# A change to a kernel

A Trainium2 kernel in raw Bass. Each change is traced through the code before it is run; then its result is given, and at the end why.

## The inputs

From the reference program:

~~~python
D_MODEL = 1024
BATCH = 1
SEQ = 256
DEPTH = 1
CTX_LEN = 256
GRID_W = 64
A_HEADS = 4
A_DK = 128
A_DV = 128
A_KW = A_HEADS * A_DK
A_VW = A_HEADS * A_DV
A_CHUNK = 64
B_WIDTH = 512
HYENA_ORDER = 2
HYENA_SHORT = 3
HYENA_EMB = 33
HYENA_BANDS = (HYENA_EMB - 1) // 2
HYENA_FFN = 64
HYENA_FAST_DECAY = 0.3
HYENA_SLOW_DECAY = 1.5
HYENA_TARGET = 1e-2
HYENA_SHIFT = 0.05
HYENA_L1_EPS = 1e-6
D_FF = 2816
N_MOD = 9
RMS_EPS = 1e-6
COL_V = 0
COL_FFW = COL_V + A_VW
COL_FBW = COL_FFW + A_KW
COL_Q = COL_FBW + A_KW
COL_G = COL_Q + A_KW
COL_HY = COL_G + A_VW
COL_MERGE = COL_HY + 3 * B_WIDTH
IN_COLS = COL_MERGE + 2 * D_MODEL
DEPTH_2 = 2
Q_BLOCK = 128
RET_CHUNK = 128
NORM_EPS = 1e-6
DIFF_HEADS = 4
DIFF_HEAD_DIM = 64
DIFF_V_DIM = 2 * DIFF_HEAD_DIM
DIFF_WIDTH = DIFF_HEADS * DIFF_V_DIM
PARTIAL_ROT_DIM = DIFF_HEAD_DIM // 4
PARTIAL_ROPE_THETA = 500000.0
RET_HEADS = 4
RET_KEY_DIM = 128
RET_VAL_DIM = 128
RET_WIDTH = RET_HEADS * RET_VAL_DIM
RET_ROPE_THETA = 10000.0
def setup_inputs(seed=0):
    out = dict(first_inputs(seed))
    for name, value in second_inputs(seed + 1).items():
        if name != "x":
            out[name + "_2"] = value
    return out
def setup_inputs(seed=0):
    import zlib
    import numpy as np
    out = dict(_drawn_inputs(seed))
    spreads = {}
    factors = {'ctx': 7.348,
     'c_ctx': 5.254,
     'hgrn_lb_logits': 8.0,
     'hyena_conv_b': 5.967,
     'hyena_freq1': 4.463,
     'hyena_freq2': 6.006,
     'diff_q_norm_2': 8.0,
     'diff_k_norm_2': 8.0,
     'diff_lam_q2_2': 8.0,
     'diff_subln_2': 5.293,
     'ret_group_norm_2': 7.334,
     'gqa_q_norm_2': 8.0,
     'gqa_k_norm_2': 8.0}
    for name, (base, spread) in spreads.items():
        noise = np.random.default_rng([zlib.crc32(name.encode()), seed]).standard_normal(out[name].shape)
        drawn = base * np.exp(spread * noise) if base else spread * noise
        out[name] = __import__('jax').numpy.asarray(drawn.astype(out[name].dtype))
    for name, factor in factors.items():
        out[name] = (out[name] * factor).astype(out[name].dtype)
    return out
~~~

## The kernel

This version passes the check below. Parts that the changes do not touch are left out, as marked.

~~~python
import math
from contextlib import ExitStack
import numpy as np
import concourse.bass as bass
from concourse import mybir
F32 = mybir.dt.float32
F32R = mybir.dt.float32r
U8 = mybir.dt.uint8
ALU = mybir.AluOpType
ACT = mybir.ActivationFunctionType
AX = mybir.AxisListType.X
ds = bass.ds
P = 128
T = 256
TT = T // P
D = 1024
KD = D // P
# ... lines 18 to 21 left out
PANEL = 2048
COLS = PANEL // KD
ROWK = PANEL // D
# ... lines 25 to 37 left out
N_UP, N_DOWN, N_BR, N_OUT = DFF // P, DFF // (P * ROWK), 512 // (P * ROWK), D // (P * ROWK)
# ... lines 39 to 41 left out
G_WIN = G_DOWN1 + N_DOWN
G_PA = G_WIN + N_WIN
# ... lines 44 to 48 left out
N_PROJ, N_MIN, N_MOUT = 30, MLP // COLS, MLP // (P * ROWK)
O_BR = N_PROJ
O_OUT = O_BR + 3 * N_BR
O_MIN = O_OUT + N_OUT
O_MOUT = O_MIN + N_MIN
# ... lines 54 to 64 left out
R_LAYER = R_DOWN2 + N_DOWN
RO_BR = 0
RO_OUT = RO_BR + 3 * N_BR
RO_MOUT = RO_OUT + N_OUT
# ... lines 69 to 126 left out
        first = (p // h) % 2 == 0
# ... lines 128 to 181 left out
def build(nc, stream, xT, ctxT, vec1, vec2, lbrow, hyw, mats, tabs, masks, posemb, hyc, window, zT, spectra, out):
    with ExitStack() as ctx:
# ... lines 184 to 188 left out
        whi, wlo = (sb(n, [P, 2, PANEL], F32R) for n in ("whi", "wlo"))
        xparts = sb("xparts", [P, 2, KD, 2 * T], F32R)
        xhi, xlo = (xparts[:, n] for n in range(2))
# ... lines 192 to 194 left out
        bigf = big[:].rearrange("p c t -> p (c t)")
# ... lines 196 to 208 left out
        ps = ctx.enter_context(nc.psum_tensor("ps", [P, 8, 512], F32))
# ... lines 210 to 245 left out
        S = W(3072, TT, HEADS, T)
# ... lines 247 to 334 left out
        K_ORDER = (4, 5, 6, 7, 0, 1, 2, 3)
        XHALVES = ((4, 5), (6, 7), (0, 1), (2, 3))
        squares_of = [bigf[:, 8192 + n * 2048:8192 + (n + 1) * 2048].rearrange("p (b t) -> p b t", t=2 * T) for n in range(2)]
        N_FIRST = 8
# ... lines 339 to 353 left out
        ADDED_AT, FOLDED_AT = (1, 2, 4, 7), (3, 5, 6)
# ... lines 355 to 358 left out
        per = {}
# ... lines 360 to 364 left out
        hi_done = sem("hi_done")
        act_whi = lsem("act_whi", 2 * len(ACT_HIGH))
        lo_done = sem("lo_done")
        hi_used = sem("hi_used")
# ... lines 369 to 427 left out
        dve_chain, act_chain = sem("dve_chain"), sem("act_chain")
# ... lines 429 to 434 left out
        h_set = sem("h_set")
        sums_out = lsem("sums_out", 12)
        sq_done, sum_done, rstd_done = lsem("sq_done", 8), lsem("sum_done", 2), lsem("rstd_done", 2)
        norm_scaled, norm_hi, norm_lo = lsem("norm_scaled", 16), lsem("norm_hi", 16), lsem("norm_lo", 16)
# ... lines 439 to 481 left out
        def at(s, l, c, base=0):
# ... lines 483 to 586 left out
        def _(pool):
            pool.wait_ge(const_set, 3)
            FIRST = 16
            def high(g, s, turn, n=PANEL):
                if isinstance(g, int) and g == G_UP1:
                    pool.wait_ge(up0_in, 16)
                    panel = first_up
                else:
                    pool.wait_ge(landed[s], (turn + 1) * 16)
                    panel = landing[:, s]
                if not isinstance(g, int) or g >= N_LEAD + 2:
                    pool.wait_ge(hi_used, g - (N_LEAD + 1))
                    pool.wait_ge(lo_done, g - (N_LEAD + 1))
                hi = whi[:, s % 2]
                pool.tensor_tensor(hi[:, 0:FIRST], panel[:, 0:FIRST], ones[:, 0:FIRST], ALU.mult)
                half = n // 2
                pool.tensor_scalar(hi[:, FIRST:half], panel[:, FIRST:half], 1.0, 0.0, ALU.mult, ALU.add).then_inc(hi_done, 1)
                pool.tensor_scalar(hi[:, half:n], panel[:, half:n], 1.0, 0.0, ALU.mult, ALU.add).then_inc(hi_done, 1)
# ... lines 605 to 619 left out
            begin, end = G_WIN + N_FIRST + 6, G_PA + 1
            whole = begin // UNROLL
            with pool.Fori(N_LEAD // UNROLL + 1, whole) as i:
                for j in range(UNROLL):
                    high(i * UNROLL + j, j, i)
            for g in range(whole * UNROLL, begin):
                high(g, g % SLOTS, g // SLOTS)
            block_products(0)
            high(begin, begin % SLOTS, begin // SLOTS)
            pool.wait_ge(xq_done, 2)
            pool.tensor_tensor(both_keys, flatc(KF[0], 4), flatc(KF[1], 4), ALU.add).then_inc(keys_summed, 1)
            high(begin + 1, (begin + 1) % SLOTS, (begin + 1) // SLOTS)
            block_products(1)
            for g in range(begin + 2, end):
                if g - G_WIN not in WIN_HIGH:
                    high(g, g % SLOTS, g // SLOTS)
            def highs(begin, end):
                whole = -(-begin // UNROLL)
                for g in range(begin, whole * UNROLL):
                    high(g, g % SLOTS, g // SLOTS)
                with pool.Fori(whole, end // UNROLL) as i:
                    for j in range(UNROLL):
                        high(i * UNROLL + j, j, i)
                for g in range(end - end % UNROLL, end):
                    high(g, g % SLOTS, g // SLOTS)
            highs(end, G_UP2 + UP2_HIGH[0])
# ... lines 646 to 654 left out
        def _(dve):
# ... lines 656 to 658 left out
            def step(ins):
                count[0] += 1
                ins.then_inc(dve_chain, 1)
                dve.wait_ge(dve_chain, count[0])
            def lstep(ins):
                link[1] += 1
                ins.then_inc(dve_link, 1)
                dve.wait_ge(dve_link, at(dve_link, link[0], link[1]))
            passed = [0]
            def low_half(g, s, h2_, made=None, c0=None):
                def part(x):
                    return x[:, h2_ * (PANEL // 2):(h2_ + 1) * (PANEL // 2)] if c0 is None else half_panel(x, h2_, c0)
                if made is None:
                    dve.wait_ge(hi_done, 2 * g - (2 * N_LEAD - 1 + passed[0]) + h2_)
                else:
                    dve.wait_ge(act_whi, made + h2_ + 1)
                if h2_ == 0 and (not isinstance(g, int) or g >= N_LEAD + 2):
                    dve.wait_ge(panel_used, g - 1)
                panel = first_up if isinstance(g, int) and g == G_UP1 else landing[:, s]
                ins = v.tensor_tensor(part(wlo[:, s % 2]), part(panel), part(whi[:, s % 2]).bitcast(F32), ALU.subtract)
                if h2_:
# ... lines 680 to 685 stand in the diff
            def low_stage(first, n, last=True):
                panel_loop(dve, first, n if last else n - 1, lambda i, g, s: low(g + 1, (s + 1) % SLOTS))
            def part_low(src, r, r_phase, t):
                dve.wait_ge(act_hi, r + 1)
                v.tensor_tensor(alo[:, r_phase % 2, :, 0:t], src, ahi[:, r_phase % 2, :, 0:t].bitcast(F32),
                                ALU.subtract).then_inc(act_lo, 1)
            def row_stage(first, n, src, r0, r_phase, t, last=True, begun=False, add_low=None, out0=0):
# ... lines 693 to 695 left out
                def body(i, g, s):
# ... lines 697 to 701 left out
                    low(g + 1, (s + 1) % SLOTS)
                    part_low(src(i + 1), r0 + (i + 1), r_phase + (s - phase) % UNROLL + 1, t)
                    if summed:
                        dve.wait_ge(sums_out, out0 + 2)
# ... lines 706 to 708 left out
                if last:
                    low(g0 + n, (phase + n) % SLOTS)
                return g0 + n
            def norm_step(k, n, src, gain, shift, dst0):
                tmp = bigf[:, 4096:4096 + KD * T].rearrange("p (k t) -> p k t", t=T)
# ... lines 714 to 718 left out
                if k >= 1:
                    j = k - 1
                    dve.wait_ge(norm_hi, n * KD + k)
                    hi = xhi[:, j, dst0:dst0 + T].bitcast(F32)
                    lo = xlo[:, j, dst0:dst0 + T]
                    v.scalar_tensor_tensor(lo, tmp[:, j], shift(j), hi, ALU.add, ALU.subtract).then_inc(norm_lo, 1)
# ... lines 725 to 727 left out
            def fold_pair(b, sq, *parts):
                for n in parts:
                    dve.wait_ge(sq_done, sq(b, n))
                    x = first_squares[n][:, 2 * b * T:2 * (b + 1) * T].rearrange("p (k t) -> p k t", t=T)
                    last = v.tensor_tensor(x[:, 0], x[:, 0], x[:, 1], ALU.add)
                last.then_inc(h_set, 1)
            def residual(out0, end, add, behind_first=lambda: None, between=lambda b: None):
                for b in range(4):
                    between(b)
                    if b < 3:
                        dve.wait_ge(sums_out, out0 + (b + 1))
                    else:
                        dve.wait_ge(panel_used, end)
                    add(b)
                    if b == 0:
                        behind_first()
            def boundary(j, out0, end, add, g, s, made=None):
                gain = boundary_gain(j)
                def lows(b):
                    for k in XHALVES[b]:
# ... lines 748 to 762 stand in the diff
                    step(v.tensor_tensor(sq[:, 0], sq[:, 0], sq[:, 2], ALU.add))
                    last = v.tensor_tensor(sq[:, 0, 0:T], sq[:, 0, 0:T], sq[:, 0, T:], ALU.add)
                last.then_inc(folded, 1)
            v.memset(ones[:], 1.0).then_inc(const_set, 1)
# ... lines 767 to 772 left out
            def mcolumn(n, who):
                return lambda k: mcol[:, 8 * n + k, who:who + 1]
# ... lines 775 to 824 left out
            def dot(d):
# ... lines 826 to 842 left out
                v.tensor_tensor(dot_sum[:, n], p[:, 0:COLS], p[:, COLS:2 * COLS], ALU.add).then_inc(dot_done, 1)
# ... lines 844 to 862 left out
            def first_scales(p):
# ... lines 864 to 866 left out
                for k in (2 * p, 2 * p + 1):
                    for n in range(2):
                        part = first_norm[:, k, n]
                        v.tensor_scalar(part, part, gcol(n)(k), mcolumn(0, n)(k), ALU.mult, ALU.add).then_inc(norm_scaled, 1)
            def first_lows(p):
                for j in (2 * p, 2 * p + 1):
                    dve.wait_ge(norm_hi, 2 * j + 2)
                    v.tensor_tensor(xlo[:, j], first_norm[:, j].rearrange("p n t -> p (n t)"), xhi[:, j].bitcast(F32),
                                    ALU.subtract).then_inc(norm_lo, 2)
            dve.wait_ge(vec_in, 16)
            dve.wait_ge(x_in, 32)
            for b in range(4):
# ... lines 879 to 882 left out
                last.then_inc(h_set, 1)
# ... lines 884 to 902 left out
            low_half(G_UP1, G_UP1 % SLOTS, 1)
            sine_argument(1)
            def beside_up1(i):
# ... lines 906 to 921 left out
                for d in DOTS_IN.get(i, ()):
# ... lines 923 to 930 left out
            for i in range(N_UP):
                g = G_UP1 + i
                low(g + 1, (g + 1) % SLOTS)
# ... lines 934 to 940 left out
            def up_stage(g0, which, t, last=True):
                def body(i, g, s):
                    low(g + 1, (s + 1) % SLOTS, up2_made(i + 1) if isinstance(i, int) else None)
# ... lines 944 to 955 left out
            dve.wait_ge(hid_done, KFF)
            row_stage(G_DOWN1, N_DOWN, hid_src(2 * T), R_DOWN1, R_DOWN1, 2 * T, begun=True)
            def down1(b):
                for n, x in ((0, h), (1, hc)):
# ... lines 960 to 966 stand in the diff
                    fold_pair(b - 2, lambda c, n: 8 + 2 * c + 1 + n, 0, 1)
                if b == 3:
                    fold_pair(2, lambda c, n: 8 + 2 * c + 1 + n, 0, 1)
            residual(0, G_DOWN1 + N_DOWN, down1, between=fold_down1)
            norm(2, h, gcol(2), mcolumn(3, 0), 0)
            norm(3, hc, gcol(3), mcolumn(3, 1), T)
            def win(i):
                low(G_WIN + i + 1, (G_WIN + i + 1) % SLOTS, win_made(i + 1))
            def bound_differences():
                dve.wait_ge(norm_lo, 4 * KD)
# ... lines 977 to 1090 left out
            for o in range(2):
# ... lines 1092 to 1106 left out
                if o == 1:
                    part_low(chunk_src(Q0)(0), R_PA, R_PA, T)
                    low(G_PA + 1, (G_PA + 1) % SLOTS)
# ... lines 1110 to 1126 left out
            low(G_PB, G_PB % SLOTS)
# ... lines 1128 to 1143 left out
            def mixed_low(i):
                low(G_OUT1 + i, (G_OUT1 + i) % SLOTS)
# ... lines 1146 to 1158 left out
            def scaled_add(col, b0):
                def add(b):
                    for k in (2 * b, 2 * b + 1):
                        last = v.scalar_tensor_tensor(h[:, k], ps[:, b0 + b, (k % 2) * T:(k % 2 + 1) * T], col(k), h[:, k],
                                                      ALU.mult, ALU.add)
                        if b == 3 or k % 2:
                            last.then_inc(h_set, 1)
# ... lines 1166 to 1174 stand in the diff
                norm_step(k, 4, h, gcol(4), mcolumn(6, 0), 0)
                if k == KD - 2:
                    low_half(G_UP2, G_UP2 % SLOTS, 1)
            dve.wait_ge(v2all_in, 16)
            v.tensor_tensor(gains[:, 0], m1("final", 0, KD), m2(0, "attn_norm", 0, KD), ALU.mult).then_inc(final_set, 1)
            up_stage(G_UP2, 1, T)
            dve.wait_ge(hid_done, 2 * KFF)
            def down2_part(b, half):
                for k in XHALVES[b]:
# ... lines 1184 to 1188 left out
            row_stage(G_DOWN2, N_DOWN, hid_src(T), R_DOWN2, R_DOWN2, T, begun=True, last=False, add_low=lambda b: down2_part(b, 1), out0=9)
# ... lines 1190 to 1192 left out
            for l in range(LAYERS):
                link[0], link[1] = l, 0
                def low_next(i, *halves):
                    j = i + 1
                    made = layer_made(l, j)
                    for h2_ in halves or (0, 1):
                        low_half(layer_panel(l, j)[0], (G_LAYER + j) % SLOTS, h2_, made, GROUP_COLS.get(j))
# ... lines 1200 to 1378 left out
                def gated_last(b):
                    if b < 3:
                        dve.wait_ge(sums_out, at(sums_out, l, b + 1, base=15))
# ... lines 1382 to 1412 left out
                end = layer_panel(l, O_OUT + N_OUT)[0]
# ... lines 1414 to 1459 left out
                end = row_stage(layer_panel(l, O_MOUT), N_MOUT, chunk_src(0), rl + RO_MOUT, R_LAYER + RO_MOUT, T,
                                last=False, begun=True, add_low=lambda b: add_half(b, 1), out0=at(sums_out, l, 6, base=15))
                dve.wait_ge(low_added, at(low_added, l, 3, base=3))
                if l < LAYERS - 1:
                    boundary(2 * l + 2, at(sums_out, l, 9, base=15), end, lambda b: add_half(b, 0).then_inc(res_done, 1),
                             end, layer_panel(l, O_MOUT + N_MOUT)[1] % SLOTS)
                else:
                    residual(at(sums_out, l, 9, base=15), end, lambda b: add_half(b, 0).then_inc(layer_done, 1))
                assert link[1] == per["dve_link"], link[1]
        @block.scalar
        def _(act):
# ... lines 1471 to 1473 left out
            def step(ins):
                count[0] += 1
                ins.then_inc(act_chain, 1)
                act.wait_ge(act_chain, count[0])
            def lstep(ins):
                link[1] += 1
                ins.then_inc(act_link, 1)
# ... lines 1481 to 1486 left out
            def squares(n, src, b):
                sq = bigf[:, (n % 2) * 2048:(n % 2) * 2048 + 2048].rearrange("p (k t) -> p k t", t=T)
                a.activation(sq[:, 2 * b:2 * b + 2], src[:, 2 * b:2 * b + 2], ACT.Square).then_inc(sq_done, 1)
            def norm_rms(n, bank):
                act.wait_ge(sum_done, n + 1)
                rms(rstd[:, n % 2], ps[:, bank, 0:T], D, 0, step).then_inc(rstd_done, 1)
            def boundary(j):
                gain = boundary_gain(j)
                def high(b):
                    act.wait_ge(res_done, 4 * j + b + 1)
                    for k in XHALVES[b]:
                        a.activation(xhi[:, k, 0:T], h[:, k], ACT.Identity, scale=gain(k)).then_inc(norm_hi, 1)
                def square(b):
# ... lines 1500 to 1505 left out
                    last.then_inc(sq_done, 1)
# ... lines 1507 to 1526 left out
            def norm_high(k, n, shift, dst0):
                tmp = bigf[:, 4096:4096 + KD * T].rearrange("p (k t) -> p k t", t=T)
                act.wait_ge(norm_scaled, n * KD + k + 1)
                a.activation(xhi[:, k, dst0:dst0 + T], tmp[:, k], ACT.Identity, bias=shift(k)).then_inc(norm_hi, 1)
            def norm_parts(n, shift, dst0):
                for k in range(KD):
                    norm_high(k, n, shift, dst0)
            def mcolumn(n, who):
                return lambda k: mcol[:, 8 * n + k, who:who + 1]
# ... lines 1536 to 1565 left out
            def weights_high(g, s, c0=None):
                half = PANEL // 2
                act.wait_ge(landed[s], (g // SLOTS + 1) * 16)
                act.wait_ge(hi_used, g - (N_LEAD + 1))
# ... lines 1570 to 1604 left out
            def mod_copy(i):
# ... lines 1606 to 1609 left out
                a.activation(mrow[:, turn_at(i) % 2], ps[:, mod_bank(i) if i < DOT_GROUP else 5, 0:COLS], ACT.Identity
                             ).then_inc(mod_copied, 1)
            def pair_copy(p):
                act.wait_ge(panel_used, 2 * (p + 1))
                a.activation(mrow[:, p % 2], ps[:, mod_bank(p), 0:COLS], ACT.Identity).then_inc(mod_copied, 1)
            def first_high_of(k):
                act.wait_ge(norm_scaled, 2 * k + 2)
                a.activation(xhi[:, k], first_norm[:, k].rearrange("p n t -> p (n t)"), ACT.Identity).then_inc(norm_hi, 2)
            act.wait_ge(const_set, 3)
            for b in range(4):
                act.wait_ge(h_set, b + 1)
                squares(0, h, b)
            act.wait_ge(ctx_in, 16)
            for b in range(4):
                squares(1, hc, b)
            log_exp()
            norm_rms(0, 2)
            norm_rms(1, 3)
# ... lines 1628 to 1661 left out
            act.dma_start(ws[:, 4096:6144], lbrow).then_inc(mixer_in, 16)
            act.dma_start(mask_in, masks).then_inc(mixer_in, 16)
            act.dma_start(dft.rearrange("p u f -> p (u f)"), hyc[:, 0:1024]).then_inc(mixer_in, 16)
            act.wait_ge(kf_out[0], 64)
            act.wait_ge(kf_out[1], 64)
# ... lines 1667 to 1680 stand in the diff
                two = ps[:, i % 4 if i < N_FIRST else 4 + i % 2].rearrange("p (u n) -> p u n", n=COLS)
                ctx_two = ps[:, 4 + i % 2].rearrange("p (u n) -> p u n", n=COLS)
                if i < 2:
                    a.activation(Vx[:, :, i * COLS:(i + 1) * COLS], two, ACT.Identity)
                    last = a.activation(Vc[:, :, i * COLS:(i + 1) * COLS], ctx_two, ACT.Identity)
                elif i < 6:
                    d, half = divmod(i - 2, 2)
                    a.activation(chunks(KF[d] + 2 * half, 2), two, ACT.Sigmoid)
                    last = a.activation(sc[d][:, :, half * COLS:(half + 1) * COLS], ctx_two, ACT.Sigmoid)
# ... lines 1690 to 1713 left out
            for n, hh in enumerate(UP):
# ... lines 1715 to 1718 left out
                a.activation(key_row.rearrange("p (b u s) -> p b u s", u=2, s=hh),
                             woven(bigf[:, KF[0] * T:], 0, HEADS * TT * P, hh), ACT.Identity).then_inc(row_set, 1)
# ... lines 1721 to 1740 left out
            a.activation(EMf[0], ps[:, 4:6].rearrange("p b t -> p (b t)"), ACT.Square).then_inc(osq_done, 1)
# ... lines 1742 to 1758 left out
            row_stage(G_PA, N_BR, chunk_src(Q0), R_PA, T)
            act.wait_ge(z_done, 4)
            act.dma_start(tab, tabs).then_inc(tab_in, 16)
            row_stage(G_PB, N_BR, chunk_src(ZC[0]), R_PB, T)
# ... lines 1763 to 1772 stand in the diff
            up_stage(G_UP2, 1, T)
            row_stage(G_DOWN2, N_DOWN, hid_src(T), R_DOWN2, T, hid_ready(1), begun=True)
            log_exp()
            act.wait_ge(final_set, 1)
            boundary(0)
            for l in range(LAYERS):
# ... lines 1779 to 1788 left out
                def projected(i):
# ... lines 1790 to 1793 left out
                    two = ps[:, VALUE_BANKS[i]].rearrange("p (u n) -> p u n", n=COLS)
                    dst, k = dests[i]
                    for u in range(TT):
# ... lines 1797 to 1802 left out
                        last = a.activation(dst[:, u, k * COLS:(k + 1) * COLS], two[:, u], ACT.Identity,
# ... lines 1804 to 1819 left out
                def head_square(n):
                    act.wait_ge(proj_out, at(proj_out, l, (7, 9, 11, 12)[n] - N_VALUES))
                    c, w = ROPES[n][:2]
                    a.activation(nsq[:, 0:w], chunks(c, w), ACT.Square).then_inc(rp_sq, 1)
# ... lines 1824 to 1886 left out
                for n in range(PAIRS):
# ... lines 1888 to 1901 left out
                    if n == 12:
                        a.activation(squares_c, chunks(RQ, 4), ACT.Square).then_inc(gn_sq, 1)
                    if n == 13:
                        act.wait_ge(gn_sum, at(gn_sum, l, 1))
                        rms(nrot, ps[:, 4:6].rearrange("p b (c t) -> p (b c) t", t=T), P, 1, lstep).then_inc(gn_rs, 1)
                        act.wait_ge(x_free, at(x_free, l, 1, base=2))
# ... lines 1908 to 1920 left out
                    if n == 9:
                        act.wait_ge(pv_out, at(pv_out, l, 4))
                        a.activation(squares_c, chunks(DQ, 4), ACT.Square).then_inc(sub_sq, 1)
# ... lines 1924 to 1967 left out
        def _(pe):
            mm = nc.tensor.matmul
            passed = [0]
            def highs_in(g, made=None):
                if made is None:
                    pe.wait_ge(hi_done, 2 * g - (2 * (N_LEAD - 1) + passed[0]))
                else:
                    pe.wait_ge(act_whi, made + 2)
# ... lines 1976 to 1978 left out
            def one_pass(w, x, s, job, first=False, last=False, ks=range(KD)):
                outs, x0, n, token, c0 = job
                for k in ks:
                    for c, (out, opens) in enumerate(outs):
                        if token:
                            a, b = x[:, k, x0 + c * P:x0 + (c + 1) * P], w[:, s % 2, k * COLS:k * COLS + n]
                        else:
                            w0 = k * COLS + c0 + c * P
                            a, b = w[:, s % 2, w0:w0 + P], x[:, k, x0:x0 + n]
                        ins = mm(out, a, b, start=first and opens and k == ks[0], stop=last and k == ks[-1],
                                 skip_group_check=True)
                return ins
            def panel(g, s, *jobs, within=None, behind=None, made=None):
# ... lines 1992 to 1996 left out
                last.then_inc(hi_used, 1)
# ... lines 1998 to 2005 left out
            def halves_apart(b0, half):
                return [(ps[:, b0 + c, half * T:(half + 1) * T], half == 0) for c in range(2)]
            def wide_panel(g, s, b0):
# ... lines 2009 to 2014 left out
                last.then_inc(hi_used, 1)
                lows_in(g)
                return one_pass(wlo, xhi, s, feature(halves_apart(b0, 0), 0, T), last=True)
            def feature(outs, x0, t, c0=0):
                return outs, x0, t, False, c0
            def token(outs, x0, n):
                return outs, x0, n, True, 0
            def row_panel(g, s, row, r, outs, t, first, last, made=None, order=range(KD), free=None):
                def one(w, x, opens_all, ends):
                    for k in range(ROWK):
                        for j in order:
# ... lines 2026 to 2029 left out
                            ins = mm(out, w[:, s % 2, c], x[:, r % 2, k, 0:t], start=opens_all and opens and k == 0,
                                     stop=ends and k == ROWK - 1, skip_group_check=True)
                    return ins
                highs_in(g, made)
                pe.wait_ge(act_hi, row + 1)
                one(whi, ahi, first, False)
                pe.wait_ge(act_lo, row + 1)
                one(whi, alo, False, False).then_inc(hi_used, 1)
                lows_in(g)
                return one(wlo, ahi, False, last)
            def row_panel_by_banks(g, s, row, r, outs, t, first, beside=None, order=range(KD), ahead=None, made=None):
                highs_in(g, made)
                lows_in(g)
                pe.wait_ge(act_lo, row + 1)
                for n, j in enumerate(order):
# ... lines 2045 to 2047 left out
                    for k in range(ROWK):
                        w = slice(k * D + j * P, k * D + (j + 1) * P)
                        hi, lo, a, b = whi[:, s % 2, w], wlo[:, s % 2, w], ahi[:, r % 2, k, 0:t], alo[:, r % 2, k, 0:t]
                        mm(out, hi, a, start=first and opens and k == 0, stop=False, skip_group_check=True)
                        ins = mm(out, hi, b, start=False, stop=False, skip_group_check=True)
                        if n == KD - 1 and k == ROWK - 1:
                            ins.then_inc(hi_used, 1)
                        ins = mm(out, lo, a, start=False, stop=k == ROWK - 1, skip_group_check=True)
                    if n % 2 and n < KD - 1:
                        ins.then_inc(sums_out, 1)
                    if beside is not None and j in (5, 6):
                        beside(j - 5)
                return ins
            def row_panel_wide(g, s, row, r, first, free=None, made=None):
                highs_in(g, made)
                pe.wait_ge(act_lo, row + 1)
                for j in K_ORDER:
                    if free is not None:
                        free(j)
                    for k in range(ROWK):
                        ins = mm(ps[:, j].rearrange("p (n t) -> p n t", t=T), whi[:, s % 2, k * D + j * P:k * D + (j + 1) * P],
                                 xparts[:, :, r % 2 * ROWK + k, 0:T], start=first and k == 0, stop=False, skip_group_check=True)
                ins.then_inc(hi_used, 1)
                lows_in(g)
                for j in K_ORDER:
                    for k in range(ROWK):
# ... lines 2074 to 2092 stand in the diff
                    if k < KD:
                        pe.wait_ge(norm_hi, base + k + 1)
                        for i in range(2):
                            if k == 0:
                                highs_in_once(g0 + i)
                            one_pass(whi, xhi, (g0 + i) % UNROLL, jobs[i], ks=(k,), first=k == 0)
                    if k:
                        pe.wait_ge(norm_lo, base + k)
                        for i in range(2):
                            last[i] = one_pass(whi, xlo, (g0 + i) % UNROLL, jobs_lo[i], ks=(k - 1,))
# ... lines 2103 to 2113 left out
            def last_panel(g, s, outs, t, beside=None, behind=None, outs_lo=None, made=None):
                job, halves = feature(outs, 0, t), (range(KD // 2), range(KD // 2, KD))
                job_lo = feature(outs_lo or outs, 0, t)
                highs_in(g, made)
                one_pass(whi, xhi, s, job, ks=halves[0], first=True)
                one_pass(whi, xlo, s, job_lo, ks=halves[0])
                lows_in(g)
                one_pass(wlo, xhi, s, job, ks=halves[0]).then_inc(x_free, 1)
                if beside is not None:
                    beside()
                one_pass(whi, xhi, s, job, ks=halves[1])
                one_pass(whi, xlo, s, job_lo, ks=halves[1]).then_inc(hi_used, 1)
                if behind is not None:
                    behind()
                return one_pass(wlo, xhi, s, job, ks=halves[1], last=True)
            def opened_all(outs):
                return [(out, True) for out in outs]
            def opened(outs):
                return [(out, c == 0) for c, out in enumerate(outs)]
            def sums(b0, t=T):
                if t == T:
                    return [(ps[:, b0 + j // 2, (j % 2) * T:(j % 2 + 1) * T], j % 2 == 0) for j in range(KD)]
                return [(ps[:, j, 0:t], True) for j in range(KD)]
            def row_stage(first, n, r0, r_phase, outs, t, by_banks=False, between=lambda: None, beside=None, order=range(KD), made=lambda i: None, free=None,
                          open_order=range(KD)):
                g0, phase = first if isinstance(first, tuple) else (first, first)
                def one(i, g, s, begins, ends):
                    r = r_phase + (s - phase) % UNROLL
                    if by_banks and ends:
                        last = row_panel_by_banks(g, s, r0 + i, r, outs, t, begins, beside, order, made=made(i))
                    else:
                        last = row_panel(g, s, r0 + i, r, outs, t, begins, ends, made(i), open_order if begins else range(KD),
# ... lines 2146 to 2152 left out
            def wide_row_stage(first, n, r0, r_phase, free, lows, made=None):
# ... lines 2154 to 2157 left out
                row_panel_wide(g0, phase % UNROLL, r0, r_phase, True, free, made).then_inc(panel_used, 1)
                nxt = (g0 + 1, phase + 1) if isinstance(first, tuple) else g0 + 1
                panel_loop(pe, nxt, n - 3, lambda i, g, s: one(i + 1, g, s))
                for x in (1, 2):
                    def ahead(m):
                        if x == 1 and m == 4:
                            pe.wait_ge(low_added, lows + 1)
                        if x == 2 and m in (0, 2):
                            pe.wait_ge(low_added, lows + 2 + m // 2)
# ... lines 2167 to 2169 left out
            def norm_sum(n, bank, b, sq, folds, apart=False):
                if b < 3:
                    pe.wait_ge(h_set, folds + FOLDED_AT[b])
                else:
                    pe.wait_ge(sq_done, sq)
                for k in (2 * b, 2 * b + 1)[:1 if b < 3 else 2]:
                    if apart and k % 2:
                        pe.wait_ge(sq_done, sq + 1)
                    x = bigf[:, (n % 2) * 2048 + k * T:(n % 2) * 2048 + (k + 1) * T]
                    last = mm(ps[:, bank, 0:T], ones[:], x, start=k == 0, stop=k == KD - 1, skip_group_check=True)
                if b == 3:
                    last.then_inc(sum_done, 1)
            def up_stage(g0, which, t, base=None):
                if base is not None:
                    high, low = ([feature(halves_apart(2 * i, x), 0, t) for i in range(2)] for x in range(2))
                    for last in two_streamed(g0, base, high, low):
                        last.then_inc(hi_used, 1)
                    for i in range(2):
                        lows_in(g0 + i)
                        one_pass(wlo, xhi, (g0 + i) % UNROLL, high[i], last=True).then_inc(panel_used, 1)
# ... lines 2190 to 2201 left out
            def halves_of(b):
                return [ps[:, b, 0:T], ps[:, b, T:2 * T]]
# ... lines 2204 to 2305 left out
            def first_sum(n):
                pe.wait_ge(const_set, 3)
                for b in range(4):
                    pe.wait_ge(sq_done, 4 * n + b + 1)
# ... lines 2310 to 2313 left out
            def first_pass(p, s, job, lo):
                if lo:
                    pe.wait_ge(norm_lo, 2 * (2 * p + 2))
                else:
                    pe.wait_ge(norm_hi, 2 * (2 * p + 2))
# ... lines 2319 to 2321 left out
            def first_panel(g, s):
                job = feature(opened_all(up_out(0)), 0, 2 * T)
# ... lines 2324 to 2334 left out
                first_pass(0, s, job, False)
                lead(5)
                first_pass(0, s, job, True)
                turn_pair(2)
                lead(6)
                first_pass(1, s, job, False)
                lead(7)
                turn_pair(3)
                first_pass(1, s, job, True)
                first_pass(2, s, job, False)
                first_pass(2, s, job, True)
                filter_layer(1)
                first_pass(3, s, job, False)
                first_pass(3, s, job, True).then_inc(hi_used, 1)
                lows_in(g)
                return one_pass(wlo, xhi, s, job, last=True)
            for i in range(N_UP):
# ... lines 2352 to 2358 left out
                else:
                    last = panel(g, s, feature(opened_all(up_out(i)), 0, 2 * T))
# ... lines 2361 to 2372 left out
                    tap_sums(o)
                    spectrum(o, KF_ORDER[0:3])
                if o < 2 and t == 3:
                    spectrum(o, KF_ORDER[3:])
            pe.wait_ge(hid_done, KFF - 1)
            pe.wait_ge(small_in, 32)
# ... lines 2379 to 2384 stand in the diff
                if j == 2:
# ... lines 2386 to 2393 stand in the diff
                    pe.wait_ge(win_out, i - 3 if i < N_FIRST else i - 1)
                bank = i % 4 if i < N_FIRST else 4 + i % 2
                if i >= 6:
                    last = panel(g, s, feature(opened(halves_of(bank)), 0, T), made=win_made(i))
                else:
                    if i >= 2:
                        pe.wait_ge(win_out, i - 1)
                    both = token(opened(halves_of(4 + i % 2)), T, COLS)
                    last = panel(g, s, both, feature(opened(halves_of(bank)), 0, T))
                last.then_inc(panel_used, 1)
            tokens_in = [token(opened(halves_of(i)), 0, COLS) for i in range(2)]
            context_in = [token(opened(halves_of(4 + i)), T, COLS) for i in range(2)]
            two_streamed(G_WIN, 2 * KD, tokens_in, tokens_in)
            for last in two_streamed(G_WIN, 3 * KD, context_in, context_in):
                last.then_inc(hi_used, 1)
            for i in range(2):
                g = G_WIN + i
                lows_in(g)
                one_pass(wlo, xhi, g % UNROLL, tokens_in[i], last=True)
                one_pass(wlo, xhi, g % UNROLL, context_in[i], last=True).then_inc(panel_used, 1)
            for i in range(2, N_FIRST):
                win(i)
            for d, order in enumerate(("after", "before")):
# ... lines 2417 to 2423 left out
                mm(ps[:, far], mt(order), lgc[:, far], start=True, stop=True)
                mm(ps[:, near], mt(order), lgc[:, near], start=True, stop=False)
# ... lines 2426 to 2479 left out
            for o in range(2):
# ... lines 2481 to 2501 left out
                if o == 0:
# ... lines 2503 to 2507 left out
                    for g in range(HEADS):
                        last = mm(halves_of(6 + g // 2)[g % 2], ones[:], EMf[0][:, g * T:(g + 1) * T], start=True, stop=True)
# ... lines 2510 to 2527 left out
                def inverse(m, c):
                    f = (Pf, Pi)[m // 2][:, m % 2, c * P:(c + 1) * P]
                    return mm(halves_of(6 + c // 2)[c % 2], f, idft[:, m], start=m == 0 and c % 2 == 0, stop=m == 3,
# ... lines 2531 to 2537 left out
                    for m in (2, 3):
                        for c in (2 * b, 2 * b + 1):
                            last = inverse(m, c)
                    last.then_inc(y_mm, 1)
# ... lines 2542 to 2551 stand in the diff
                if j in (0, 2):
                    pe.wait_ge(up_summed, N_UP - 1 + j // 2)
            wide_row_stage(G_DOWN2, N_DOWN, R_DOWN2, R_DOWN2, up2_free, 0, up2_made(N_UP))
            for l in range(LAYERS):
# ... lines 2556 to 2562 left out
                    mm(ps[:, 2, 0:2], ones[:], scol[:, 32:34], start=True, stop=True).then_inc(lam_mm, 1)
                def proj(i):
                    if 4 <= i < N_VALUES + 2:
                        pe.wait_ge(value_out, at(value_out, l, i - 3 if i < 6 else i - 1))
                    elif i >= N_VALUES + 2:
# ... lines 2568 to 2574 stand in the diff
                        last = panel(g, s, token(opened(halves_of(j)), 0, COLS),
                                     within=turn_rstd if l == 0 and i == 3 else None,
                                     behind=(lambda: boundary_sums(0)) if l == 0 and i == 2 else None)
                    elif i < N_PROJ - 1:
                        last = panel(g, s, feature(opened(halves_of(j)), 0, T), made=layer_made(l, i))
                    else:
                        last = last_panel(g, s, opened(halves_of(j)), T)
                    last.then_inc(panel_used, 1)
                def head_sums(n):
                    c, w = ROPES[n][:2]
                    pe.wait_ge(rp_sq, at(rp_sq, l, n + 1))
                    for x in range(w):
                        last = mm(halves_of(2 + x // 2)[x % 2], mt("block64"), nsq[:, x], start=True, stop=True)
# ... lines 2588 to 2698 left out
                def branch_opening():
                    off = N_BR
                    outs = [(halves_of(BRANCH_BANKS[1][j // 2])[j % 2], j % 2 == 0) for j in range(KD)]
                    g, s, row = layer_panel(l, O_BR + off)[0], (G_LAYER + O_BR + off) % UNROLL, rl + RO_BR + off
                    r = (R_LAYER + RO_BR + off) % 2
                    def part(w, x, js, opens_all=False, ends=False):
                        for k in range(ROWK):
                            for j in js:
                                last = mm(outs[j][0], w[:, s % 2, k * D + j * P:k * D + (j + 1) * P], x[:, r, k, 0:T],
                                          start=opens_all and outs[j][1] and k == 0, stop=ends and k == ROWK - 1,
# ... lines 2709 to 2712 left out
                    part(whi, ahi, range(4), opens_all=True)
                    attend(7)
                    part(whi, ahi, (4, 5), opens_all=True)
                    pe.wait_ge(act_lo, row + 1)
                    part(whi, alo, range(6))
                    pe.wait_ge(pv_out, at(pv_out, l, 8))
                    part(whi, ahi, (6, 7), opens_all=True)
                    part(whi, alo, (6, 7)).then_inc(hi_used, 1)
                    lows_in(g)
                    part(wlo, ahi, range(KD)).then_inc(panel_used, 1)
# ... lines 2723 to 2727 left out
                outs = [(halves_of(OUT_BANKS[j // 2])[j % 2], j % 2 == 0) for j in range(KD)]
                row_stage(layer_panel(l, O_OUT), N_OUT, rl + RO_OUT, R_LAYER + RO_OUT, outs, T, by_banks=True, order=K_ORDER,
                          made=lambda i: layer_made(l, O_OUT + i))
                mfirst = layer_panel(l, O_MIN)
                def up(i, g, s):
                    if not isinstance(i, int) or i >= 2:
# ... lines 2734 to 2740 stand in the diff
                    else:
                        last = wide_panel(g, s, b0)
                    last.then_inc(panel_used, 1)
                for i in range(4):
# ... lines 2745 to 2753 left out
                wide_row_stage(layer_panel(l, O_MOUT), N_MOUT, rl + RO_MOUT, R_LAYER + RO_MOUT, min_free, at(low_added, l, 0, base=3))
def _column_panels(w, cols):
    w = w[:, cols] if cols is not None else w
    n = w.shape[1] // COLS
    return w.reshape(KD, P, n, COLS).transpose(2, 1, 0, 3).reshape(n, P, PANEL)
# ... lines 2759 to 2769 left out
    both = np.stack([gate.reshape(D, KFF, P), up.reshape(D, KFF, P)], 2).reshape(D, KFF * 2 * P)
    return _column_panels(both, None)
def kernel(**inputs):
# ... lines 2773 to 2784 left out
    order = np.concatenate([dv, rv, gv, gv, dq, dk, gq, gk[:64], gk[:64], gk[64:], gk[64:], rq, rk, rg, gates])
    for l in range(LAYERS):
        panels += [_column_panels(x["w_in_2"][l], order)] + [_row_panels(x["w_branch_2"][l][b]) for b in (2, 0, 1)]
# ... lines 2788 to 2826 left out
~~~

## The check

Each version is built for the chip and then run in the instruction-level simulator with its race detector on. The run must end, and the outputs must be finite and agree with the reference within bounds. A version can fail by a data race, a semaphore race, a deadlock, NaN or inf, wrong values, a read of memory that it has not written, or a refusal by the build. The simulator fills memory that was never written with NaN and refuses most reads of bytes that still belong to an earlier tile.

## Change 1, to the kernel above

~~~diff
--- before.py
+++ after.py
@@ -680,6 +680,7 @@
                     ins.then_inc(lo_done, 1)
                     if made is not None:
                         passed[0] += 2
+                return ins
             def low(g, s, made=None):
                 low_half(g, s, 0, made)
                 low_half(g, s, 1, made)
@@ -748,15 +749,16 @@
                         dve.wait_ge(norm_hi, (5 + j) * KD + 2 * b + XHALVES[b].index(k) + 1)
                         v.scalar_tensor_tensor(xlo[:, k, 0:T], h[:, k], gain(k), xhi[:, k, 0:T].bitcast(F32), ALU.mult,
                                                ALU.subtract).then_inc(norm_lo, 1)
+                lows_behind = {1: (0,), 3: (1, 2)} if j == 0 else {1: (0,), 2: (1,), 3: (2,)}
                 def step_of(b):
                     add(b)
-                    if b:
-                        lows(b - 1)
-                residual(out0, end, step_of, lambda: low_half(g, s, 0, made))
+                    for x in lows_behind.get(b, ()):
+                        lows(x)
+                residual(out0, end, step_of, lambda: low_half(g, s, 0, made).then_inc(norm_lo, 1))
                 lows(3)
                 low_half(g, s, 1, made)
             def fold(j, n=1):
-                dve.wait_ge(sq_done, 21 + 4 * j + 4)
+                dve.wait_ge(sq_done, 22 + 4 * j + 4)
                 for sq in squares_of[:n]:
                     v.tensor_tensor(sq[:, 0], sq[:, 0], sq[:, 1], ALU.add)
                     step(v.tensor_tensor(sq[:, 2], sq[:, 2], sq[:, 3], ALU.add))
@@ -960,7 +962,9 @@
                     for k in (2 * b, 2 * b + 1):
                         last = v.scalar_tensor_tensor(x[:, k], ps[:, k, n * T:(n + 1) * T], gains[:, 5 + n, k:k + 1], x[:, k],
                                                       ALU.mult, ALU.add)
-                    if n or b == 3:
+                        if b == 3 and n == 0:
+                            last.then_inc(h_set, 1)
+                    if n:
                         last.then_inc(h_set, 1)
             def fold_down1(b):
                 if b >= 2:
@@ -1166,9 +1170,9 @@
                 return add
             def fold_out1(b):
                 if b >= 2:
-                    fold_pair(b - 2, lambda c, n: 16 + c + 1, 0)
+                    fold_pair(b - 2, lambda c, n: 17 + c + 1, 0)
                 if b == 3:
-                    fold_pair(2, lambda c, n: 16 + c + 1, 0)
+                    fold_pair(2, lambda c, n: 17 + c + 1, 0)
             residual(6, G_OUT1 + N_OUT, scaled_add(mcolumn(5, 0), 0), between=fold_out1)
             low_half(G_UP2, G_UP2 % SLOTS, 0)
             for k in range(KD + 1):
@@ -1667,14 +1671,21 @@
             row_stage(G_DOWN1, N_DOWN, hid_src(2 * T), R_DOWN1, 2 * T, hid_ready(0), begun=True)
             log_exp()
             for b in range(4):
-                act.wait_ge(h_set, 4 + ADDED_AT[b])
-                squares(2, h, b)
-                if b == 3:
-                    act.wait_ge(h_set, 4 + ADDED_AT[3] + 1)
+                if b < 3:
+                    act.wait_ge(h_set, 4 + ADDED_AT[b])
+                    squares(2, h, b)
+                else:
+                    for c in range(2):
+                        act.wait_ge(h_set, 4 + ADDED_AT[3] + c)
+                        a.activation(bigf[:, (6 + c) * T:(7 + c) * T], h[:, 6 + c], ACT.Square).then_inc(sq_done, 1)
+                    act.wait_ge(h_set, 4 + ADDED_AT[3] + 2)
                 squares(3, hc, b)
             norm_rms(2, 0)
+            norm_high(0, 2, mcolumn(3, 0), 0)
+            norm_high(1, 2, mcolumn(3, 0), 0)
             norm_rms(3, 1)
-            norm_parts(2, mcolumn(3, 0), 0)
+            for k in range(2, KD):
+                norm_high(k, 2, mcolumn(3, 0), 0)
             norm_parts(3, mcolumn(3, 1), T)
             def win(i):
                 act.wait_ge(panel_used, G_WIN + i + 1)
@@ -1763,10 +1774,10 @@
             row_stage(G_OUT1, N_OUT, chunk_src(MG), R_OUT1, T, lambda i: act.wait_ge(gate1_done, 1 + i + 1))
             log_exp()
             for b in range(3):
-                act.wait_ge(h_set, 12 + ADDED_AT[b])
+                act.wait_ge(h_set, 13 + ADDED_AT[b])
                 squares(4, h, b)
             for c in range(2):
-                act.wait_ge(h_set, 12 + ADDED_AT[3] + c)
+                act.wait_ge(h_set, 13 + ADDED_AT[3] + c)
                 a.activation(bigf[:, (6 + c) * T:(7 + c) * T], h[:, 6 + c], ACT.Square).then_inc(sq_done, 1)
             norm_rms(4, 6)
             norm_parts(4, mcolumn(6, 0), 0)
@@ -2074,19 +2085,30 @@
                         ins = mm(ps[:, j, 0:T], wlo[:, s % 2, k * D + j * P:k * D + (j + 1) * P], ahi[:, r % 2, k, 0:T],
                                  start=False, stop=False, skip_group_check=True)
                 return ins
-            def streamed(g, s, job, base, order=range(KD), per=1, ends=True, job_lo=None, made=None):
+            def streamed(g, s, job, j, job_lo=None, made=None):
+                base, half_low = (5 + j) * KD, (5 + j) * KD + j + 1
+                def high(b):
+                    pe.wait_ge(norm_hi, base + 2 * (b + 1))
+                    one_pass(whi, xhi, s, job, ks=XHALVES[b], first=b == 0)
+                def low(b):
+                    pe.wait_ge(norm_lo, half_low + 2 * (b + 1))
+                    return one_pass(whi, xlo, s, job_lo or job, ks=XHALVES[b])
+                def weights_low(b, last=False):
+                    return one_pass(wlo, xhi, s, job, ks=XHALVES[b], last=last)
                 highs_in(g, made)
-                for n in range(0, KD + 2, 2):
-                    if n >= 2:
-                        pe.wait_ge(norm_lo, base + per * n)
-                        last = one_pass(whi, xlo, s, job_lo or job, ks=order[n - 2:n])
-                    if n < KD:
-                        pe.wait_ge(norm_hi, base + per * (n + 2))
-                        one_pass(whi, xhi, s, job, ks=order[n:n + 2], first=n == 0)
-                if ends:
-                    last.then_inc(hi_used, 1)
+                high(0)
+                high(1)
+                low(0)
+                high(2)
+                weights_low(2)
+                low(1)
+                high(3)
+                weights_low(3)
+                low(2)
+                low(3).then_inc(hi_used, 1)
                 lows_in(g)
-                return one_pass(wlo, xhi, s, job, last=True)
+                weights_low(0)
+                return weights_low(1, True)
             def two_streamed(g0, base, jobs, jobs_lo):
                 last = [None, None]
                 for k in range(KD + 1):
@@ -2379,6 +2401,10 @@
             def both_sums(b):
                 for n in range(2):
                     norm_sum(n, n, b, 8 + 2 * b + 1 + n, 4)
+            def remaining_sums(n):
+                for b in (1, 2):
+                    norm_sum(n, n, b, 8 + 2 * b + 1 + n, 4)
+                norm_sum(n, n, 3, 8 + (9 if n else 7), 4, apart=n == 0)
             def up1_free(j):
                 if j == 4:
                     pe.wait_ge(mod_added, 1 + SINCE + N_GROUP)
@@ -2386,8 +2412,8 @@
                     pe.wait_ge(hid_done, KFF)
             row_stage(G_DOWN1, N_DOWN, R_DOWN1, R_DOWN1, sums(0, 2 * T), 2 * T, by_banks=True, beside=lambda b: both_sums(0) if b else None, free=up1_free,
                       open_order=(0, 1, 6, 7, 5, 4, 2, 3))
-            for b in (1, 2, 3):
-                both_sums(b)
+            for n in range(2):
+                remaining_sums(n)
             def win(i):
                 g, s = G_WIN + i, (G_WIN + i) % UNROLL
                 if i >= 4:
@@ -2542,10 +2568,10 @@
             row_stage(G_PA, N_BR, R_PA, R_PA, sums(0), T)
             row_stage(G_PB, N_BR, R_PB, R_PB, sums(4), T, by_banks=True)
             row_stage(G_OUT1, N_OUT, R_OUT1, R_OUT1, sums(0), T, by_banks=True,
-                      beside=lambda b: norm_sum(4, 6, 0, 16 + 1, 12) if b else None)
+                      beside=lambda b: norm_sum(4, 6, 0, 17 + 1, 13) if b else None)
             for b in (1, 2):
-                norm_sum(4, 6, b, 16 + b + 1, 12)
-            norm_sum(4, 6, 3, 16 + 4, 12, apart=True)
+                norm_sum(4, 6, b, 17 + b + 1, 13)
+            norm_sum(4, 6, 3, 17 + 4, 13, apart=True)
             up_stage(G_UP2, 1, T, base=4 * KD)
             pe.wait_ge(hid_done, KFF + 20)
             def up2_free(j):
@@ -2568,7 +2594,7 @@
                         pe.wait_ge(proj_out, at(proj_out, l, i - 1 - N_VALUES))
                     (g, s), j = (layer_panel(l, i)[0], (G_LAYER + i) % UNROLL), VALUE_BANKS[i] if i < N_VALUES else i % 2
                     if i == 0:
-                        last = streamed(g, s, token(opened(halves_of(j)), 0, COLS), (5 + 2 * l) * KD, order=K_ORDER)
+                        last = streamed(g, s, token(opened(halves_of(j)), 0, COLS), 2 * l)
                     elif i in GROUP_COLS:
                         last = panel(g, s, feature(opened(halves_of(j)[0:1]), 0, T, GROUP_COLS[i]), made=layer_made(l, i))
                     elif i < N_VALUES:
@@ -2734,7 +2760,7 @@
                         pe.wait_ge(relu_done, at(relu_done, l, 0) + (i - 1))
                     b0 = 2 * ((s - mfirst[1]) % 2)
                     if isinstance(i, int) and i == 0:
-                        last = streamed(g, s, feature(halves_apart(b0, 0), 0, T), (6 + 2 * l) * KD, order=K_ORDER,
+                        last = streamed(g, s, feature(halves_apart(b0, 0), 0, T), 2 * l + 1,
                                         job_lo=feature(halves_apart(b0, 1), 0, T), made=layer_made(l, O_MIN))
                     elif isinstance(i, int) and i == N_MIN - 1:
                         last = last_panel(g, s, halves_apart(b0, 0), T, outs_lo=halves_apart(b0, 1))
~~~

### Trace

**Step 1. The diff, hunk by hunk.**
- `low_half` now returns `ins`, the `wlo` half write.
- DVE `boundary`: a `lows_behind` table; the first `low_half` gets `.then_inc(norm_lo, 1)`. `fold` waits on `sq_done` 22 instead of 21.
- DVE `down1`: `h_set` at b=3, n=0 is raised per k.
- `fold_out1`: `sq_done` base 17 instead of 16.
- ACT after G_DOWN1: the last squares of `h` are split into k=6 and k=7. `norm_high(0..1, 2)` moves ahead of `norm_rms(3, 1)`.
- ACT before norm 4: `h_set` base 13 instead of 12.
- PE `streamed`: new order of passes, touching `whi`, `wlo`, `xhi`, `xlo`, `norm_lo`, `norm_hi`, `hi_used`.
- PE `remaining_sums`: banks 0 and 1, finishing n=0 before n=1.
- PE norm 4 sums: bases 17 and 13.
- Two `streamed` calls: they now pass the boundary index.

**Step 2. `h_set` in `down1`.** Four increments come first. Residual order is add 0 (1), add 1 (2), fold 0 (3), add 2 (4), fold 1 (5), fold 2 (6), then add 3. At b=3, n=0, `if b == 3 and n == 0:` sits in the k loop, so k=6 gives 7 and k=7 gives 8; `if n:` then gives 9. ACT waits for 4+7, 4+8 and `4 + ADDED_AT[3] + 2` = 4+9. The total is 13, which is the new base in `act.wait_ge(h_set, 13 + ADDED_AT[b])` and in the norm 4 sums. The counts agree.

**Step 3. `sq_done`.** Norms 0 and 1 give 8. For b<3 the two `squares` calls give 2 each, so 14. The k=6 square gives 15, k=7 gives 16, and `hc` gives 17. `norm_sum(n, n, 3, 8 + (9 if n else 7), 4, apart=n == 0)` waits for 15 then 16 for n=0, and for 17 for n=1. The folds for c<3 keep their numbers 8+2c+1+n. Norm 4 adds 3+2 and ends at 22, the new base in `fold`. These are consistent. `boundary_sums` on PE is left out, so its waits cannot be checked.

**Step 4. Does the extra `norm_lo` increment spoil any count?** Before boundary 0 there are 16 from `first_lows` and 24 from norms 2 to 4, which makes 40. Each boundary now adds 9. For index j, `half_low = (5 + j) * KD + j + 1` is 40 + 9j + 1: 41, 50, 59, 68 for j = 0 to 3. `behind_first` runs at b=0, and `lows(0)` first runs at b=1, so the half-panel increment precedes the x lows on the DVE queue. `lsem("norm_lo", 16)` keeps 16 per layer, but the printed waits on `norm_lo` use absolute counts. A use through `at` could only stand in lines left out. The h2_=0 instruction carries no other increment, since `lo_done` is raised only under `if h2_:`.

**Step 5. Does `streamed` read `wlo` too early?** `weights_low(2)` takes k=0,1 and `weights_low(3)` takes k=2,3: columns 0 to 1023, the first half. `low(0)` has waited for 40 + 9j + 3, which includes that half write. `weights_low(0)` and `weights_low(1)` take k=4 to 7 and come after `lows_in(g)`. `xhi` for k=0,1 is covered by `high(2)`, and for k=2,3 by `high(3)`. The opening matmul is `high(0)` with `first=b == 0`, so the bits are cleared before any pass accumulates. All eight k occur in each of the three passes. `hi_used` follows the last `whi` read. This place holds.

**Step 6. `lows_behind` at j=0.** At b=3 the DVE does `add(3)`, then `lows(1)` and `lows(2)`, then `lows(3)`. These wait for `norm_hi`, raised by ACT after `res_done` of the same b, already given. No cycle appears on the printed lines.

**Step 7. Can the moved `norm_high` calls deadlock?** ACT: `norm_rms(2, 0)` waits for `sum_done` 3, given by PE at the end of `remaining_sums(0)`. `norm_high(0, 2)` waits for `norm_scaled` 17, from DVE `norm_step`, whose front lines are left out. `norm_rms(3, 1)` waits for `sum_done` 4, and PE reaches that without any of norm 2's `norm_high` calls. DVE at k=3 waits for `norm_hi` 19, given after `norm_rms(3, 1)`. No cycle there.

**Step 8. What did the old order protect, and is bank 1 still safe?** `norm_sum(1, 1, ...)` writes `ps[:, 1, 0:T]`. ACT reads it in `norm_rms(3, 1)`: `rms(rstd[:, n % 2], ps[:, bank, 0:T], ...)`. The next PE work after `remaining_sums` is `two_streamed(G_WIN, 2 * KD, tokens_in, tokens_in)`, with `tokens_in = [token(opened(halves_of(i)), 0, COLS) for i in range(2)]`. So job 0 writes bank 0 and job 1 writes bank 1, both halves, opening with start.

At k=0 PE waits only for `pe.wait_ge(norm_hi, base + k + 1)`, which is `norm_hi` ≥ 17, and for `highs_in_once`. The 17th increment is that of `norm_high(0, 2)`. In the old code ACT issued it after both `norm_rms` calls, so it followed the bank 1 read. Now it comes before `norm_rms(3, 1)`. ACT still has `norm_high(1, 2)`, with its wait for `norm_scaled` 18, to pass before it reads bank 1.

**Step 9. Does any other wait close it?** The lines of `two_streamed` before the first matmul are all printed except the body of `highs_in_once`, which takes only a panel number. The Pool's `high` for G_WIN and G_WIN+1 waits for `landed` of its own panel, and for `hi_used` and `lo_done`, tied to earlier panels. No wait for `rstd_done` 4 stands between `remaining_sums` and `two_streamed`. Bank 0 is protected: its reader `norm_rms(2, 0)` stands ahead of `norm_high(0, 2)`. Bank 1 has no such chain, and `sum_done` runs from PE to ACT, the wrong direction.

The Trainium skill, in "PSUM — Partial Sum Buffer", says a TensorE write and a ScalarE read of one bank and quadrant at once raise a collision, and that such accesses must be guarded by semaphore. Here the opening matmul can also overwrite the context sum before it is read.

**Step 10. Forecast.** The counting in the other hunks agrees. The fault is an unordered pair on PSUM bank 1: the PE write of WIN panel 1 against the ACT read of the norm 3 sum. It is unordered on every schedule, so a race detector should report it whatever the timing. Wrong values could follow, but the race would be met first.

Verdict before the run: it fails with a data race (chance of passing: 6 in 100).

### Result

The version failed with a data race.

~~~text
PsumBankConflict: PSUM bank conflict (core 0): PE WRITE(ps) and the earlier Activation READ(ps) both use PSUM bank 1, partitions 0-31, and nothing orders them: the earlier instruction is Activation instruction #104 and engine PE is only synchronized with Activation instructions through #102.
Prior Instruction I-4698 : ACT Activation wait:S[sum_done]>=4 out=[dt.float32@rstd_set+256:[[512, 128], [1, 256]]] in=[dt.float32@ps_set+512:[[4096, 128], [1, 256]], dt.float32@eps_set:[[2, 128], [1, 1]], 0.0009765625, 0] func=ActivationFunctionType.Ln  update:S[act_chain]++1
Current Instruction I-8234 :  PE Matmult wait:S[hi_done]>=70 out=[dt.float32@ps_set+512:[[4096, 128], [1, 256]]] in=[dt.float32r@whi_set:[[4096, 128], [1, 256]], dt.float32r@xparts_set:[[8192, 128], [1, 128]]] start_tensor_calc=True stop_tensor_calc=False tile_size=(128, 128) tile_position=(0, 0) 
~~~

## Trying a fix

Steps 8 and 9 found this: I-4698, the `Ln` waiting for `sum_done` 4, reads bank 1 in `norm_rms(3, 1)`; I-8234 opens `tokens_in[1]` there. PE knows Activation only through #102, not #104. PE must wait for `rstd_done` 4, needed by job 1 alone.

~~~diff
--- before.py
+++ after.py
@@ -2110,5 +2110,5 @@
                 weights_low(0)
                 return weights_low(1, True)
-            def two_streamed(g0, base, jobs, jobs_lo):
+            def two_streamed(g0, base, jobs, jobs_lo, second_free=0):
                 last = [None, None]
                 for k in range(KD + 1):
@@ -2117,4 +2117,6 @@
                         for i in range(2):
                             if k == 0:
+                                if i and second_free:
+                                    pe.wait_ge(rstd_done, second_free)
                                 highs_in_once(g0 + i)
                             one_pass(whi, xhi, (g0 + i) % UNROLL, jobs[i], ks=(k,), first=k == 0)
@@ -2430,5 +2432,5 @@
             tokens_in = [token(opened(halves_of(i)), 0, COLS) for i in range(2)]
             context_in = [token(opened(halves_of(4 + i)), T, COLS) for i in range(2)]
-            two_streamed(G_WIN, 2 * KD, tokens_in, tokens_in)
+            two_streamed(G_WIN, 2 * KD, tokens_in, tokens_in, 4)
             for last in two_streamed(G_WIN, 3 * KD, context_in, context_in):
                 last.then_inc(hi_used, 1)
~~~

Norms 0 to 3 raise `rstd_done` once each, so 4 follows the bank 1 read through the `act_chain` steps. ACT reaches it after two `norm_high` calls, which need DVE but no new PE work, so no cycle appears. Both early `norm_high` calls and the first job's start stay. The remaining risks are a left-out increment of `rstd_done` and a second fault in the reordered `streamed` or in left-out `boundary_sums`; both look small. Chance of passing: 86 in 100.

The patched version passed the check.

The run confirms that the wait for `rstd_done` 4 orders the pair and closes no cycle; the patched version was not run on a chip. It cures the fault. Job 1's first pass, and what PE queues behind it, now waits until ACT has finished `norm_rms(3, 1)`, so part of that overlap is given up; another PSUM bank for that sum might keep it, if one is free at that point, which the printed lines do not show. That norms 0 to 3 are the only sources of `rstd_done` up to there is likely but not shown, since lines are left out.

## Why change 1 failed

Where another engine still has to read an earlier sum in a PSUM bank, PE may open a new sum over the same bytes only if that read is ordered before it, and elsewhere in the same quadrants of that bank only if the two are ordered. The check demands this order, and the PSUM page of the Trainium skill says that unguarded TensorE and ScalarE accesses of one bank and quadrant can collide. The opening matmul could also overwrite the sum, so a chip is exposed too (not run).

Before the change `norm_rms(3, 1)` stood ahead of all of `norm_parts(2, ...)` on ACT. The first `norm_hi` count that PE waits for therefore came after the read, and that queue order was the only guard on the printed lines.

The trace in hindsight. The forecast was right. Step 8 decided it, and step 9 found nothing else that orders the pair. Step 9 rested on the unprinted body of `highs_in_once`; the message settles that doubt. Step 3 left `boundary_sums` open, step 4 left other uses of `norm_lo` open, and steps 6 and 7 cleared cycles on printed lines while the front of `norm_step` is left out. The failing run stopped too early to settle those, but the patched version keeps the same counts and passed, with no deadlock in the simulator. The trace named no second fault.

To carry over. When an instruction that raises a semaphore is moved ahead of a read on the same queue, check every wait of another engine on that count: the old order may have been the only thing keeping that engine's next write off the bytes, or the PSUM bank, being read.
